# A change to a kernel

A Trainium2 kernel in raw Bass. Each change is traced through the code before it is run; then its result is given, and at the end why.

## The inputs

From the reference program:

~~~python
D_MODEL = 1024
BATCH = 1
SEQ = 256
DEPTH = 2
GRID_W = 64
CTX_LEN = 256
NA_HEAD_DIM = 64
NA_HEADS = (D_MODEL // 2) // NA_HEAD_DIM
NA_WIDTH = NA_HEADS * NA_HEAD_DIM
NA_KH = 8
NA_KW = 16
ML_HEAD_DIM = 128
ML_HEADS = (D_MODEL // 2) // ML_HEAD_DIM
ML_WIDTH = ML_HEADS * ML_HEAD_DIM
ML_CHUNK = 128
ML_GATE_CAP = 15.0
AB_IN_WIDTH = 3 * NA_WIDTH + 4 * ML_WIDTH + 4 * ML_HEADS
RW_HEAD_DIM = 64
RW_HEADS = D_MODEL // RW_HEAD_DIM
RW_DECAY_LORA = 64
RW_AAA_LORA = 64
RW_GATE_LORA = 160
RW_GN_EPS = 64e-5
D_FF = 4 * D_MODEL
ROPE_BASE = 10000.0
NORM_EPS = 1e-6
N_EVEN = (DEPTH + 1) // 2
N_ODD = DEPTH // 2
BLOCK = 128
D_FF_2 = 2816
EPS = 1e-6
SB_HEADS = 8
SB_HEAD_DIM = 64
SB_WIDTH = SB_HEADS * SB_HEAD_DIM
SG_GROUPS = 8
SG_GROUP_DIM = 64
SG_WIDTH = SG_GROUPS * SG_GROUP_DIM
SG_CHUNK = 128
EVEN_IN = 3 * SB_WIDTH + 2 * SG_WIDTH
EVEN_MIX = SB_WIDTH + SG_WIDTH
MLA_HEADS = 16
MLA_NOPE = 64
MLA_ROPE = 32
MLA_QK = MLA_NOPE + MLA_ROPE
MLA_V = 64
MLA_Q_LORA = 512
def setup_inputs(seed=0):
    out = dict(first_inputs(seed))
    for name, value in second_inputs(seed + 1).items():
        if name != "x":
            out[name + "_2"] = value
    return out
def setup_inputs(seed=0):
    import zlib
    import numpy as np
    out = dict(_drawn_inputs(seed))
    spreads = {}
    factors = {'na_q_norm': 8.0,
     'na_k_norm': 8.0,
     'na_rpb': 8.0,
     'ml_head_norm': 8.0,
     'rw_w1': 8.0,
     'rw_w2': 8.0,
     'rw_a0': 7.715,
     'rw_lnx_w': 6.427,
     'rw_lnx_b': 8.0,
     'ffn_pre_norm_2': 5.851,
     'mix_norm_2': 4.069,
     'sgu_ln_gain_2': 8.0,
     'sgu_ln_bias_2': 8.0,
     'mla_q_lora_gain_2': 8.0,
     'mla_kv_lora_gain_2': 8.0,
     'mla_q_gain_2': 8.0,
     'mla_k_gain_2': 8.0,
     'xmem_norm_2': 8.0,
     'xmem_mem_norm_2': 8.0,
     'xmem_q_gain_2': 8.0,
     'xmem_k_gain_2': 8.0,
     'ffn_post_norm_2': 7.003}
    for name, (base, spread) in spreads.items():
        noise = np.random.default_rng([zlib.crc32(name.encode()), seed]).standard_normal(out[name].shape)
        drawn = base * np.exp(spread * noise) if base else spread * noise
        out[name] = jnp.asarray(drawn.astype(out[name].dtype))
    for name, factor in factors.items():
        out[name] = (out[name] * factor).astype(out[name].dtype)
    return out
~~~

## The kernel

This version passes the check below. Parts that the changes do not touch are left out, as marked.

~~~python
from contextlib import ExitStack
import numpy as np
import concourse.bass as bass
from concourse import mybir
ALU = mybir.AluOpType
ACT = mybir.ActivationFunctionType
F32 = mybir.dt.float32
F32R = mybir.dt.float32r
I32 = mybir.dt.int32
AX = mybir.AxisListType
P = 128
T = 256
# ... lines 13 to 27 left out
    col, key = np.arange(P)[:, None] % GRID_W, np.arange(GRID_W)[None, :]
# ... lines 29 to 46 left out
        before = s64 > t64 if z == 0 else s64 < t64
# ... lines 48 to 81 left out
    def wait_ge(self, sem, value):
        if self.passed.get(sem.name, 0) < value:
            self.eng.wait_ge(sem, value)
            self.passed[sem.name] = value
def bidir_dual_stack(nc, a, out, scratch_mod, scratch_rpb, noted):
    const_at, n_const = constant_columns()
    with ExitStack() as ctx:
        def sb(name, shape, dt=F32):
            return ctx.enter_context(nc.sbuf_tensor(name, shape, dt))
        sems, count, now, stages, own, tiles = {}, {}, {}, {}, {}, {}
        def sem(name):
            if name not in sems:
                sems[name] = ctx.enter_context(nc.semaphore(name))
            return sems[name]
        def stage(side, name):
            stages[side.name] = name
# ... lines 98 to 102 left out
        def up(side, event=None):
            name = f"{stages[side.name]}_by_{side.name}"
            own[side.name] = (add(name, 1, event), count[name])
            return own[side.name][0], 1
# ... lines 107 to 110 left out
        def when(event):
            if noted is None:
                return sem("uncounted"), 1
            name, value = noted[event]
            return sem(name), value
        def also(event, same):
            now[event] = now[same]
        def bank(b, tile):
            last, tiles[b] = tiles.get(b), tile
            return (sem("setup_by_pe"), 0) if last is None else when(("read", last))
        x = sb("x", [P, 2, D])
        cx = sb("cx", [P, 2, D])
        sc2 = sb("sc2", [P, 3, 512])
# ... lines 124 to 142 left out
        psum = ctx.enter_context(nc.psum_tensor("psum", [P, 8, 512], F32))
# ... lines 144 to 146 left out
        def area(at, *shape, rounded=False):
            n = int(np.prod(shape))
            v = (arena_parts if rounded else arena)[:, at:at + n]
            if len(shape) == 1:
                return v
            names = "abcde"[:len(shape)]
            return v.rearrange(f"p ({' '.join(names)}) -> p {' '.join(names)}",
                               **{k: s for k, s in zip(names[1:], shape[1:])})
# ... lines 155 to 240 left out
        AHEAD = {}
        for key, names, n in (("mlp0", mlp_slabs("mlp0"), 1), ("mlp0c", mlp_slabs("mlp0c"), 1),
                              ("mlp1", mlp_slabs("mlp1"), 1), ("pre0", ffn_slabs("pre0"), 1), ("sbg", sbg_slabs, 1),
                              ("mem0", mem_slabs(0), 1), ("post0", ffn_slabs("post0"), 1),
                              ("pre1", ffn_slabs("pre1"), 1), ("mem1", mem_slabs(1), 1),
                              ("post1", ffn_slabs("post1"), 1)):
# ... lines 247 to 255 left out
        def high_act(act, name, halves=(0, 1)):
# ... lines 257 to 261 left out
            for h in halves:
                k = slice(4 * h, min(4 * h + 4, rows))
                nc.scalar.copy(high_view(name)[:, k, :], raw_view(name)[:, k, :]).then_inc(*up(act, ("high", name, h)))
        def low_dve(dve, name, h):
            stage(dve, "split")
            k = slice(4 * h, min(4 * h + 4, slab_rows(name)))
            dve.wait_ge(*when(("high", name, h)))
            nc.vector.tensor_tensor(low_view(name)[:, k, :], raw_view(name)[:, k, :],
                                    high_view(name).bitcast(F32)[:, k, :], ALU.subtract)\
                .then_inc(*up(dve, ("low", name, h)))
# ... lines 272 to 281 left out
        def rows3_pe(pe, name, lhs, kt, n_total, banks, tiles=(0, 1), first=0, key=None, hidden=None):
            stage(pe, "rows")
            for n in range(first, n_total // 512):
                for k0 in range(0, kt, 8):
                    w = (name, n, k0 // 8)
                    nk = min(8, kt - k0)
                    for t in range(2):
                        b = banks[(2 * (n - first) + t) % 4]
                        if k0 == 0:
                            pe.wait_ge(*bank(b, (name, n, tiles[t])))
# ... lines 292 to 301 left out
                        if k0 + nk == kt and t == 0:
                            ins.then_inc(*up(pe, (name, "full", n, tiles[t])))
                    if k0 + nk == kt:
                        ins.then_inc(*up(pe, (name, "full", n, tiles[1])))
# ... lines 306 to 316 left out
        def norm_act(act, key, src, needs=()):
# ... lines 318 to 359 left out
        PLUS = {"L0m": (0, 0, 3), "C0m": (0, 1, 3), "L1a": (1, 0, 0), "C1a": (1, 1, 0), "L1m": (1, 0, 3)}
        GAINS = {"pre": "ffn_pre", "mix": "mix", "xx": "xmem", "post": "ffn_post"}
# ... lines 362 to 369 left out
        def norm_rows(key, t):
            if key == "C0m":
                return area(4096 + 1024 * t, 1024)
            if key == "L1a":
                return area(11264 + 1024 * t, 1024)
            return sc[:, 2 * t:2 * t + 2, :].rearrange("p a b -> p (a b)")
# ... lines 376 to 382 stand in the diff
            s = norm_stat(act, key)
            nc.scalar.activation(sc[:, 4 + n, :], norm_tile(key, t)[:, 512 * n:512 * n + 512], ACT.Square,
                                 scale=D ** -0.5, accum_out=s[:, 2 * t + n:2 * t + n + 1]).then_inc(*up(act, (key, "squares", n, t)))
            act.wait_ge(*latest(act))
        def norm_rstd_pool(pool, key, t):
            stage(pool, "norm")
# ... lines 389 to 397 left out
        def norm_tile_dve(dve, key, t):
            stage(dve, "norm")
            s = norm_stat(None, key)
            if key in PLUS and t == 0:
                layer, v, i = PLUS[key]
                nc.vector.tensor_scalar(plus_column(key), mcol(layer, v, i + 1), 1.0, None, ALU.add)\
                    .then_inc(*up(dve, (key, "scale")))
            dve.wait_ge(*when((key, "rstd", t)))
            for n in range(2):
                c = slice(512 * n, 512 * n + 512)
                nc.vector.tensor_scalar(norm_rows(key, t)[:, c], norm_tile(key, t)[:, c], s[:, 6 + t:7 + t], None,
                                        ALU.mult).then_inc(*up(dve, (key, "normed", t) if n else (key, "half normed", t)))
        def norm_turn_pe(pe, key):
            stage(pe, "norm")
            norm_stat(None, key)
            for t in range(2):
                rows = norm_rows(key, t)
                for k in range(KT):
                    pe.wait_ge(*when((key, "half normed" if k < 4 else "normed", t)))
                    if t == 0 and k % 2 == 0:
                        pe.wait_ge(*bank(norm_bank(key, k // 2), (key, k // 2)))
                    at = 256 * (k % 2) + 128 * t
                    ins = nc.tensor.transpose(psum[:, norm_bank(key, k // 2), at:at + 128],
                                              rows[:, 128 * k:128 * k + 128], ident)
                    if t and k % 2:
                        ins.then_inc(*up(pe, (key, "turned", k // 2)))
        def norm_out_act(act, key):
            stage(act, "norm")
            scale, shift, dest = norm_form(key)
            off = 256 if key[0] == "C" else 0
            if key in PLUS:
                act.wait_ge(*when((key, "scale")))
            for k in range(KT):
                b = k // 2
                if dest is None and b % 2 == 0:
                    continue
                act.wait_ge(*when((key, "turned", b)))
                src_ = psum[:, norm_bank(key, b), 256 * (k % 2):256 * (k % 2) + 256]
                to = hT[:, k, off:off + 256] if dest is None else dest[0][:, k, :]
                if shift is None:
                    ins = nc.scalar.activation(to, src_, ACT.Copy, scale=scale[:, k:k + 1])
                else:
                    ins = nc.scalar.activation(to, src_, ACT.Identity, bias=shift[:, k:k + 1], scale=scale[:, k:k + 1])
                if dest is not None:
                    ins.then_inc(*up(act, (key, "high", k)))
                else:
                    ins.then_inc(*up(act, ((key, "part"), k)))
                    if k % 2:
                        also(("read", (key, b)), ((key, "part"), k))
        def norm_out_dve(dve, key):
            stage(dve, "norm")
            scale, shift, dest = norm_form(key)
            off = 256 if key[0] == "C" else 0
            for k in range(KT):
                b = k // 2
                if dest is None and b % 2:
                    continue
                src_ = psum[:, norm_bank(key, b), 256 * (k % 2):256 * (k % 2) + 256]
                if dest is None:
                    dve.wait_ge(*when((key, "turned", b)))
                    to = hT[:, k, off:off + 256]
                    if shift is None:
                        ins = nc.vector.tensor_scalar(to, src_, scale[:, k:k + 1], None, ALU.mult)
                    else:
                        ins = nc.vector.tensor_scalar(to, src_, scale[:, k:k + 1], shift[:, k:k + 1], ALU.mult, ALU.add)
                elif shift is None:
                    dve.wait_ge(*when((key, "high", 2 * b + 1)))
                    ins = nc.vector.scalar_tensor_tensor(dest[1][:, k, :], src_, scale[:, k:k + 1],
                                                         dest[0].bitcast(F32)[:, k, :], ALU.mult, ALU.subtract)
                else:
                    dve.wait_ge(*when((key, "high", 2 * b + 1)))
                    full = sc2[:, k % 2, 0:256]
                    nc.vector.tensor_scalar(full, src_, scale[:, k:k + 1], shift[:, k:k + 1], ALU.mult, ALU.add)\
                        .then_inc(*up(dve))
                    dve.wait_ge(*latest(dve))
                    ins = nc.vector.tensor_tensor(dest[1][:, k, :], full, dest[0].bitcast(F32)[:, k, :], ALU.subtract)
                ins.then_inc(*up(dve, ((key, "part"), k)))
                if k % 2:
                    also(("read", (key, b)), ((key, "part"), k))
            dve.wait_ge(*when((key, "turned", 3)))
# ... lines 478 to 537 left out
        def first_high_act(act):
            stage(act, "norm")
            for k in range(KT):
                act.wait_ge(*when(("first", k)))
                nc.scalar.copy(ab_high_x[:, k, :], hT[:, k, :]).then_inc(*up(act, ("first high", k)))
        def rows_pe(pe, name, lhs, tiles, kt, n_total, banks, needs=(), only=None, each=None):
# ... lines 544 to 547 left out
            for n in range(0, n_total, 512):
# ... lines 549 to 553 left out
                for k0 in range(0, kt, 8):
# ... lines 555 to 565 left out
                            ins.then_inc(*up(pe, (name, "full", n // 512, tile)))
                    if k0 + nk == kt:
                        ins.then_inc(*up(pe, (name, "full", n // 512, tiles[-1])))
# ... lines 569 to 571 left out
        def rows_bank(name, n, i, tiles, banks):
            return banks[(n * len(tiles) + i) % len(banks)]
# ... lines 574 to 618 left out
        def bias_pool(pool):
            stage(pool, "bias")
            pool.wait_ge(*when(("dma", "rpb")))
# ... lines 622 to 624 left out
            pool.wait_ge(*when(("dma", "rpb rows")))
# ... lines 626 to 630 left out
            pool.wait_ge(*when(("dma", "bias")))
            pool.wait_ge(*when(("dma", "const rest")))
# ... lines 633 to 637 left out
        def setup_pe(pe):
            pe.wait_ge(*when(("dma", "const")))
            for i, (rows, ev) in enumerate(((ROWS_A, "vec_a"), (ROWS_B, "vec_b"))):
                pe.wait_ge(*when(("dma", ev)))
# ... lines 642 to 648 left out
                nc.vector.tensor_copy(col[:, 0:n], psum[:, i, 0:n]).then_inc(*up(dve, ("read", ("vec", i))))
# ... lines 650 to 658 left out
        def ada_matmuls(pe, part):
# ... lines 660 to 664 left out
            pe.wait_ge(*when(("dma", f"ada_b {part}")))
            pe.wait_ge(*when(("dma", "const")))
# ... lines 667 to 688 left out
        def ada_rows_act(act, part):
            stage(act, "ada")
            act.wait_ge(*when(("ada", "full", part)))
            nc.scalar.copy(ada_groups, psum[:, ADA_BANK[part], :]).then_inc(*up(act, ("read", ("ada", part))))
# ... lines 693 to 708 left out
        def ada_sum_act(act, part, b):
# ... lines 710 to 712 left out
            nc.scalar.copy(adab[base:base + 2 * ns, :], psum[0:2 * ns, b, :]).then_inc(*up(act, ("read", ("sum", part))))
# ... lines 714 to 761 left out
        def ab_high_act(act, n, h):
# ... lines 763 to 768 left out
            nc.scalar.copy(ab_high_at(n, h), ab_raw(n, h)).then_inc(*up(act, ("ab high", n, h)))
# ... lines 770 to 783 left out
        def ab_in_pe(pe):
            stage(pe, "ab")
            for i, n in enumerate(AB_ORDER):
                for h in range(1 if n == 7 else 2):
                    pe.wait_ge(*when(("ab low", n, h)))
                    high, low = ab_high_at(n, h), ab_low(n, h)
                    if n == 7:
                        pe.wait_ge(*bank(4, "gates"))
# ... lines 792 to 795 left out
                        ins.then_inc(*up(pe, ("gates", "full")))
# ... lines 797 to 914 left out
        def att_pe(pe, key, units, needs=(), queue=None, each=0, every=1):
# ... lines 916 to 948 left out
        def att_dve(dve, key, units, scale, probs=True, after_first=(), mem_after={}, rows=None):
# ... lines 950 to 981 left out
            def normalise(i):
# ... lines 983 to 990 left out
                nc.vector.tensor_scalar(sc2[:, i % 2, 0:n], sc[:, 2 + i % 2, 0:n], ri, None, ALU.mult).then_inc(*up(dve, (key, "probs", i)))
# ... lines 992 to 1002 left out
        def att_act(act, key, units, scale, needs=(), rows=None):
# ... lines 1004 to 1025 left out
        def att_probsT(act, key, units, i):
# ... lines 1027 to 1030 left out
            nc.scalar.copy(sc[:, 4 + i % 2, 0:n], psum[:, 2 + i % 2, 0:n]).then_inc(*up(act, (key, "probsT", i)))
# ... lines 1032 to 1034 left out
        def out_high_act(act, name, k, n):
# ... lines 1036 to 1038 left out
            nc.scalar.copy(out_high[:, k:k + n, :], hT[:, k:k + n, 0:256]).then_inc(*up(act, (name, "high", k + n - 1)))
# ... lines 1040 to 1052 left out
        def att_out(act, key, units, i):
            u = units[i]
            act.wait_ge(*when((key, "out", i)))
            for j, ((vs, part), dst) in enumerate(zip(u["v"], u["dst"])):
                w = dst.shape[0]
                nc.scalar.copy(dst, psum[part:part + w, 4 + i % 2, P * j:P * j + P]).then_inc(*up(act, ("read", (key, "o", i)) if j == len(u["v"]) - 1 else None))
# ... lines 1059 to 1104 left out
        def gates_act(act):
            stage(act, "gates")
            act.wait_ge(*when("gatecol"))
            act.wait_ge(*when(("dma", "rpb rows")))
            act.wait_ge(*when(("gates", "full")))
            for g in range(4):
                rows = slice(32 * g, 32 * g + 4)
                nc.scalar.activation(capped[g], psum[rows, 4, :], ACT.Tanh, bias=stat[rows, 204:205],
                                            scale=1 / 15.0).then_inc(*up(act, ("read", "gates") if g == 3 else None))
# ... lines 1114 to 1124 left out
        def gates_dve(dve):
            stage(dve, "gates")
            dve.wait_ge(*when(("dma", "gate_b")))
# ... lines 1128 to 1170 left out
        def decay_act(act):
# ... lines 1172 to 1177 left out
            nc.scalar.activation(ge[0:4], ge[0:4], ACT.Exp, scale=-1.0).then_inc(*up(act, "gate rows"))
            act.wait_ge(*latest(act))
        def decay_pe(pe):
            stage(pe, "decay")
            pe.wait_ge(*when("gate rows"))
            pe.wait_ge(*bank(1, "gate columns"))
# ... lines 1184 to 1194 left out
            ins.then_inc(*up(pe, "gate columns full"))
        def decay_out_dve(dve):
            dve.wait_ge(*when("gate columns full"))
            nc.vector.tensor_copy(sc2[:, 2, 0:160], psum[:, 1, 0:160]).then_inc(*up(dve, ("read", "gate columns")))
            dve.wait_ge(*latest(dve))
            nc.vector.tensor_scalar(sc2[:, 2, 0:32], sc2[:, 2, 0:32], -1.0, None, ALU.mult).then_inc(*up(dve, "minus i"))
# ... lines 1201 to 1324 left out
        def ml_pool(pool):
            stage(pool, "ml")
            pool.wait_ge(*when("v ones"))
            pool.wait_ge(*when(("read", "gate columns")))
# ... lines 1329 to 1352 left out
                    nc.vector.tensor_tensor(y, psum[:, b, 0:128], y, ALU.add).then_inc(*up(dve, ("read", ("ml", "P", i, z))))
                else:
                    nc.vector.tensor_copy(y, psum[:, b, 0:128]).then_inc(*up(dve, ("read", ("ml", "P", i, z))))
# ... lines 1356 to 1439 left out
        def merge_pe(pe):
            stage(pe, "merge")
            for t in range(4):
                pe.wait_ge(*when(("merge", "gated", t)))
                pe.wait_ge(*bank(t, ("merge", t)))
# ... lines 1445 to 1457 stand in the diff
            stage(dve, "gated")
            dve.wait_ge(*when((name, "full", n, t)))
            dst = (x if t < 2 else cx)[:, t % 2, 512 * n:512 * n + 512]
            tmp = sc2[:, 0, :]
            nc.vector.tensor_tensor(tmp, psum[:, b, :], gates[t // 2][:, 512 * n:512 * n + 512], ALU.mult).then_inc(*up(dve, ("read", (name, n, t))))
            dve.wait_ge(*latest(dve))
            nc.vector.tensor_tensor(dst, dst, tmp, ALU.add).then_inc(*up(dve, (name, "added", n, t)))
            dve.wait_ge(*latest(dve))
# ... lines 1466 to 1469 left out
        def cat_high_act(act):
            stage(act, "cat")
            act.wait_ge(*when(("mlT", "full", 7)))
            nc.scalar.copy(cat_high[0], hT[:, 0:4, :]).then_inc(*up(act, "cat high"))
# ... lines 1474 to 1480 left out
        def ab_out_high_act(act, n, h):
            stage(act, "ab_out split")
            act.wait_ge(*when(("slab", slab_at[("ab_out", n, 0)])))
            act.wait_ge(*when("gate columns full"))
# ... lines 1485 to 1488 left out
            nc.scalar.copy(ab_out_high[n, h], ab_out_half(raw_view, n, h)).then_inc(*up(act, ("ab_out high", n, h)))
# ... lines 1490 to 1519 left out
        gates_m = (area(8192, 1024), area(9216, 1024))
        c_parts = [hT_parts[:, :, 256 * q:256 * q + 256] for q in range(2)]
        def mlp_pe(pe, name, src, tiles, key):
            stage(pe, "mlp")
            for kind, n, g in MLP_ORDER:
                w = (f"{name}_{kind}", n, g)
                if kind == "up" and n == 0:
# ... lines 1527 to 1542 left out
                    if name == "mlp0":
                        norm_turn_pe(pe, "C0m")
                        stage(pe, "mlp")
                elif kind == "up":
                    for unit in (2 * n, 2 * n + 1):
# ... lines 1548 to 1557 left out
                                                           src[q][:, k, :], start=(k == 0 and i == 0),
                                                           stop=(k == 7 and i == 2))
# ... lines 1560 to 1565 stand in the diff
                            pe.wait_ge(*bank(b, (name + "_down", n, tiles[t])))
                        for k in range(8):
# ... lines 1568 to 1574 left out
                        if g == 3 and t == 0:
                            ins.then_inc(*up(pe, (name + "_down", "full", n, tiles[0])))
                    if g == 3:
                        ins.then_inc(*up(pe, (name + "_down", "full", n, tiles[1])))
                        also(("used", slab_at[w]), (name + "_down", "full", n, tiles[1]))
# ... lines 1580 to 1598 left out
        def mlp_dve(dve, name, following=()):
            names = mlp_slabs(name)
            low_slabs(dve, names[len(AHEAD[name]):2])
            for m, (kind, n, g) in enumerate(MLP_ORDER):
                if kind == "up":
                    stage(dve, "mlp")
                    for unit in (2 * n, 2 * n + 1):
                        g_, at = unit // 4, 2 * (unit % 4)
                        t = sc[:, unit % 2, :]
                        high, low = [v[:, at:at + 2, :].rearrange("p a b -> p (a b)") for v in hid_groups[g_ % 2]]
                        dve.wait_ge(*when((name, "relu", unit)))
                        nc.vector.scalar_tensor_tensor(t, psum[:, unit % 4, :], 0.0, t, ALU.max, ALU.mult)\
                            .then_inc(*up(dve, ("read", (name, unit))))
                        dve.wait_ge(*latest(dve))
                        if g_ >= 2:
                            dve.wait_ge(*when(("used", slab_at[(name + "_down", 1, g_ - 2)])))
                        nc.vector.tensor_copy(high, t).then_inc(*up(dve))
                        dve.wait_ge(*latest(dve))
                        nc.vector.tensor_tensor(low, t, high.bitcast(F32), ALU.subtract)\
                            .then_inc(*up(dve, (name, "hidden", unit)))
                    if name == "mlp0" and n == 0:
                        norm_out_dve(dve, "C0m")
                if m + 2 < len(names):
                    for h in range(2):
                        low_dve(dve, names[m + 2], h)
            low_slabs(dve, following)
        KAPPA = float(np.exp(-0.5))
# ... lines 1626 to 1631 stand in the diff
        VS = area(14336, 8, 8, 64)
        gT = area(18432, 8, 256)
        g2_sb = area(20480, 2, 1024)
# ... lines 1635 to 1640 left out
        sc2f = sc2[:, :, :].rearrange("p a b -> p (a b)")
# ... lines 1642 to 1676 left out
        MU = dict(r=0, w=1, k=2, v=3, a=4, g=5)
        HH = (slice(0, 64), slice(64, 128))
        chunk_start = cst("select4", P)
# ... lines 1680 to 1690 stand in the diff
                .then_inc(landing("g2a"), 16)
            nc.gpsimd.dma_start(g2_sb[0:32, 1, :], a["rw_g2"][0, 128:160])\
                .then_inc(landing("g2b"), 16)
            pool.wait_ge(*when(("C1a", "normed", 1)))
            nc.gpsimd.dma_start(a2_sb, a["rw_a2"][0].rearrange("z r d -> (z r) d"))\
                .then_inc(landing("a2"), 16)
        def values_sp(sp):
            for n in range(2):
                for t in range(4):
                    sp.wait_ge(*when(("rw", "mix used", 5)))
# ... lines 1701 to 1706 left out
        def mix_dve(dve):
            h = hTf.rearrange("p (g t) -> p g t", t=256)
            def shift(half):
                stage(dve, "mix")
                for k in range(KT):
                    dve.wait_ge(*when(((("L1a", "C1a")[half], "part"), k)))
# ... lines 1713 to 1719 left out
            def mix(i):
                stage(dve, "mix")
                m = MIXES[i]
                if i >= 2:
                    dve.wait_ge(*when(("rw", "mix used", i - 2)))
# ... lines 1725 to 1736 stand in the diff
                mix(i)
            nc.vector.tensor_scalar(one_ka, colA[:, ROWS_A["k_a"]:ROWS_A["k_a"] + 8], -1.0, 1.0,
# ... lines 1739 to 1743 left out
            dve.wait_ge(*latest(dve))
            nc.vector.memset(chunks(chunk_start)[:, :, 0:1], 0.0).then_inc(*up(dve))
# ... lines 1746 to 1756 stand in the diff
                    for j, n in enumerate((128,) if m != "g" else (128, 32)):
                        pe.wait_ge(*bank(j, (name, j)))
                        for k in range(KT):
                            ins = nc.tensor.matmul(psum[0:n, j, 0:w], s[:, k, P * j:P * j + n], x_[:, k, 0:w],
                                                   start=(k == 0), stop=(k == 7))
# ... lines 1762 to 1783 stand in the diff
                        for j in range(4):
                            pe.wait_ge(*bank(j, ("rw_" + m, n, j)))
                            for k in range(KT):
                                ins = nc.tensor.matmul(psum[:, j, 0:w], s[:, k, P * j:P * j + P], x_[:, k, 0:w],
                                                       start=(k == 0), stop=(k == 7))
# ... lines 1789 to 1794 stand in the diff
                    for n in range(2):
                        for t in range(4):
                            stage(pe, "proj")
                            s = slab(pe, ("rw_v", n, 0))
                            pe.wait_ge(*bank(v_bank(n, t), ("rw_v", n, t)))
                            for k in range(KT):
                                ins = nc.tensor.matmul(psum[:, v_bank(n, t), :], x_[:, k, P * t:P * t + P], s[:, k, :],
# ... lines 1802 to 1808 left out
                    also(("rw", "mix used", i), ("rw_v", "full", 1, 3))
        def v_bank(n, t):
            return 5 + (4 * n + t) % 3
        def values_act(act, n, t):
            stage(act, "proj")
            act.wait_ge(*when(("rw", "mixed", 5)))
            act.wait_ge(*when(("rw_v", "full", n, t)))
            nc.scalar.copy(v_rows[n][:, t, :], psum[:, v_bank(n, t), :]).then_inc(*up(act, ("read", ("rw_v", n, t))))
# ... lines 1817 to 1825 left out
        def proj_act(act):
            for i, m in enumerate(MIXES):
                stage(act, "proj")
                if m in "wa":
                    act.wait_ge(*when(((m + "1", 0, 0), "full", 0)))
                    act.wait_ge(*when(("C1a", "normed", 1)))
# ... lines 1832 to 1834 left out
                elif m == "g":
                    name = ("g1", 0, 0)
                    for j, n in enumerate((128, 32)):
                        act.wait_ge(*when((name, "full", j)))
                        nc.scalar.activation(sc2[0:n, 0, 256 * j:256 * j + 256], psum[0:n, j, 0:256],
# ... lines 1840 to 1856 stand in the diff
        EARLY = 17
        OFF32, OFF64 = 6, 7
# ... lines 1859 to 1889 left out
        def prep_pe(pe, f, tick):
# ... lines 1891 to 1893 left out
            if f == 0 and tick == EARLY - TICKS:
                pe.wait_ge(*when(("dma", "w2")))
                pe.wait_ge(*when(("dma", "a2")))
# ... lines 1897 to 1923 left out
        def prep_act(act, f, tick):
# ... lines 1925 to 1927 left out
            if tick == -7 and f == 0:
                act.wait_ge(*when("rw columns"))
                act.wait_ge(*when(("rw", "mix used", 4)))
# ... lines 1931 to 1961 left out
        def prep_dve(dve, f, tick):
# ... lines 1963 to 1965 left out
            if tick == -7:
                if f == 0:
                    dve.wait_ge(*when(("rw", "mix used", 4)))
# ... lines 1969 to 1972 left out
                nc.vector.tensor_scalar(kk, kT[:, f, :], colr("k_k", f), None, ALU.mult).then_inc(*up(dve))
# ... lines 1974 to 2018 left out
            if tick in (10, 15):
                z = tick // 15
                if f == 1 and z:
                    dve.wait_ge(*when(("dma", "VS")))
# ... lines 2023 to 2164 left out
        def walk_pe(pe, f, hop):
# ... lines 2166 to 2168 left out
            if f == 0 and hop == 0:
                pe.wait_ge(*when(("dma", "VS")))
# ... lines 2171 to 2219 left out
        def walk_act(act, f, hop):
# ... lines 2221 to 2230 left out
            for z in range(2):
                if part == 0:
                    act.wait_ge(*when(("W", "full", f, i, z)))
                    nc.scalar.copy(Wt[z], walk_tile(z, 0)).then_inc(*up(act, ("W", "out", f, i, z)))
                    also(("read", ("W", f, i, z)), ("W", "out", f, i, z))
                if part == 1:
# ... lines 2237 to 2240 left out
                    nc.scalar.copy(Ut[z], walk_tile(z, 1)).then_inc(*up(act, ("U", "out", f, i, z)))
# ... lines 2242 to 2319 left out
        def readout_dve(dve, f, step):
# ... lines 2321 to 2350 left out
                nc.vector.tensor_tensor(o, o, psum[:, 4, 256:512], ALU.add).then_inc(*up(dve, ("read", ("y", f))))
            if step == 8:
                dve.wait_ge(*when(("read", ("y", f))))
                nc.vector.tensor_tensor(o, o, gT[:, f, :], ALU.mult).then_inc(*up(dve, ("rw gated", f)))
# ... lines 2355 to 2397 left out
            return 1 + tick % 2 if tick < 20 else 1
        def gain(name, layer=0, n=8):
# ... lines 2400 to 2405 stand in the diff
                    dve.wait_ge(*when((name, "full", n, i)))
                    b = rows_bank(name, n, i, range(2), banks)
# ... lines 2408 to 2420 stand in the diff
        hid_parts = [area(at, 22, 256, rounded=True) for at in (0, 5632)]
        def swiglu_pe(pe, key):
# ... lines 2423 to 2455 left out
        def swiglu_dve(dve, key, following=(), norm=None):
# ... lines 2457 to 2486 left out
        def even_pool(pool):
            stage(pool, "even")
            pool.wait_ge(*when(("pre0_down", "added", 1, 1)))
# ... lines 2490 to 2502 left out
        def even_in_pe(pe):
# ... lines 2504 to 2522 left out
            pe.wait_ge(*when(("dma", "sgu w")))
# ... lines 2524 to 2528 left out
        def even_in_act(act):
# ... lines 2530 to 2532 left out
            for n in range(2):
                stage(act, "even")
                for j in range(4):
                    act.wait_ge(*when(("sbg", "full", n, j)))
                    nc.scalar.copy((eq, ek)[n][:, j, :], psum[:, j, 0:256]).then_inc(*up(act, ("read", ("sbg", n, j))))
# ... lines 2538 to 2546 left out
        def even_gate_dve(dve):
# ... lines 2548 to 2562 left out
            dve.wait_ge(*when(("dma", "ln gain")))
            dve.wait_ge(*when(("dma", "ln bias")))
# ... lines 2565 to 2587 left out
            for t in range(2):
                dve.wait_ge(*when(("mixed", "full", t)))
# ... lines 2590 to 2600 left out
        def even_gate_pe(pe, queue):
# ... lines 2602 to 2605 left out
            for t in range(2):
                pe.wait_ge(*bank(2 + t, ("mixed", t)))
# ... lines 2608 to 2610 left out
                ins.then_inc(*up(pe, ("mixed", "full", t)))
# ... lines 2612 to 2704 left out
        def rstd_pool(pool, v, width, before, event, eps=EPS):
# ... lines 2706 to 2718 left out
        def angles_dve(dve):
            stage(dve, "angles")
            dve.wait_ge(*when(("dma", "positions")))
# ... lines 2722 to 2781 left out
        def mla_act(act):
            stage(act, "mla")
            act.wait_ge(*when(("pre1_down", "full", 1, 1)))
            for n in range(2):
                for t in range(2):
                    act.wait_ge(*when(("mla_in", "full", n, t)))
                    w = 512 if n == 0 else 288
                    nc.scalar.copy((cq, ckv)[n][:, t, :], psum[:, 2 * n + t, 0:w]).then_inc(*up(act, ("read", ("mla_in", n, t))))
# ... lines 2790 to 2803 left out
        def mla_dve(dve):
# ... lines 2805 to 2847 left out
            dve.wait_ge(*when(("dma", "q_gain")))
            dve.wait_ge(*when(("dma", "k_gain")))
# ... lines 2850 to 2898 left out
        def mem_high_act(act):
            stage(act, "mem")
            for half_ in range(2):
                act.wait_ge(*when(("read", ("xm0", 2 * half_ + 1))))
                nc.scalar.copy(mem_high[half_], hT[:, 4 * half_:4 * half_ + 4, 256:512]).then_inc(*up(act, ("mem high", half_)))
# ... lines 2904 to 2941 left out
            nc.vector.tensor_copy(xvm[l][:, i, n, :], psum[:, 6 + i, 256:512]).then_inc(*up(dve, ("read", (f"xkv{l}", n, i))))
# ... lines 2943 to 2977 left out
                    nc.vector.tensor_scalar(dst, src, colB[:, at:at + 1], None, ALU.mult).then_inc(*up(dve, ("read", (f"xT{l}", i))))
# ... lines 2979 to 3015 left out
        def _(eng):
# ... lines 3017 to 3035 left out
            for n in range(2):
                for t in range(2):
                    sp.wait_ge(*when(("post1_down", "added", n, t)))
# ... lines 3039 to 3042 left out
        def _(eng):
# ... lines 3044 to 3072 left out
            ab_out_pe(pe, 1, 0)
            ab_out_pe(pe, 1, 1)
# ... lines 3075 to 3081 stand in the diff
                prep_pe(pe, 1, tick - TICKS)
            rw_o = rw_o_matmuls(pe)
# ... lines 3084 to 3087 left out
            norm_turn_pe(pe, "L1m")
            mlp_pe(pe, "mlp1", x_parts, (0, 1), "L1m")
            norm_turn_pe(pe, "pre0")
            swiglu_pe(pe, "pre0")
            norm_turn_pe(pe, "mix0")
# ... lines 3093 to 3120 left out
        def _(eng):
# ... lines 3122 to 3146 left out
            for key in ("L0m", "C0m"):
                for t in range(2):
                    squares_act(act, key, "ab_out", 0, t)
            act.wait_ge(*when(("ab_out half", 1)))
            high_ahead(act, "mlp0")
            for t in range(2):
                squares_act(act, "L0m", "ab_out", 1, t)
            norm_out_act(act, "L0m")
            for t in range(2):
                squares_act(act, "C0m", "ab_out", 1, t)
            mlp_act(act, "mlp0")
            high_ahead(act, "mlp0c")
            for n in range(2):
# ... lines 3160 to 3169 stand in the diff
                prep_act(act, 1, tick - TICKS)
            for f in range(9):
                slot_act(act, f)
            act.wait_ge(*when(("rw gated", 7)))
            high_ahead(act, "mlp1")
            for n in range(2):
                for t in range(2):
                    squares_act(act, "L1m", "rw_o", n, t)
            norm_out_act(act, "L1m")
            mlp_act(act, "mlp1")
            high_ahead(act, "pre0")
            for n in range(2):
                for t in range(2):
                    squares_act(act, "pre0", "mlp1_down", n, t)
            norm_out_act(act, "pre0")
# ... lines 3185 to 3240 left out
        def _(eng):
# ... lines 3242 to 3263 left out
            for tag in ("gate a0", "gate a1"):
                dve.wait_ge(*when(("dma", tag)))
            for t in range(4):
                gated_row_dve(dve, "ab_out", 0, t, ab_out_bank[0][t], gates_a)
            low_slabs(dve, AHEAD["mlp0"])
            for t in range(2):
                gated_row_dve(dve, "ab_out", 1, t, ab_out_bank[1][t], gates_a)
                norm_tile_dve(dve, "L0m", t)
            norm_out_dve(dve, "L0m")
            for t in (2, 3):
                gated_row_dve(dve, "ab_out", 1, t, ab_out_bank[1][t], gates_a)
                norm_tile_dve(dve, "C0m", t - 2)
# ... lines 3276 to 3283 stand in the diff
            for tick in range(EARLY, TICKS):
                near_dve(dve, 0, tick)
# ... lines 3286 to 3291 left out
            gated_rows_dve(dve, "rw_o", range(2), [0, 1, 2, 3], gates_r, ("gate r",), {0: "L1m"})
            low_dve(dve, AHEAD["mlp1"][0], 0)
# ... lines 3294 to 3301 stand in the diff
            even_gate_dve(dve)
            stick_dve(dve)
            mem_norm_dve(dve, 0, 0)
            add_rows_dve(dve, "sbg_out", [4, 5, 6, 7], 1.0, AHEAD["mem0"], "xx0")
            norm_out_dve(dve, "xx0")
# ... lines 3307 to 3311 left out
            add_rows_dve(dve, "xo0", [4, 5, 6, 7], 1.0, AHEAD["post0"], "post0")
            norm_out_dve(dve, "post0")
            swiglu_dve(dve, "post0", AHEAD["pre1"], "pre1")
            norm_out_dve(dve, "pre1")
# ... lines 3316 to 3334 left out
        def _(eng):
# ... lines 3336 to 3347 left out
            pool.wait_ge(*when(("dma", "mod 1")))
            pool.wait_ge(*when(("dma", "mod 2")))
# ... lines 3350 to 3432 left out
~~~

## The check

Each version is built for the chip and then run in the instruction-level simulator with its race detector on. The run must end, and the outputs must be finite and agree with the reference within bounds. A version can fail by a data race, a semaphore race, a deadlock, NaN or inf, wrong values, a read of memory that it has not written, or a refusal by the build. The simulator fills memory that was never written with NaN and refuses most reads of bytes that still belong to an earlier tile.

## Change 1, to the kernel above

~~~diff
--- before.py
+++ after.py
@@ -376,7 +376,7 @@
         def norm_tile(key, t):
             return (cx if key[0] == "C" else x)[:, t, :]
         def norm_bank(key, b):
-            return b + 4
+            return b if key == "L1a" else b + 4
         def squares_act(act, key, name, n, t):
             stage(act, "norm")
             act.wait_ge(*when((name, "added", n, t + 2 if key[0] == "C" else t)))
@@ -1445,13 +1445,15 @@
                 for h in range(4):
                     ins = nc.tensor.transpose(psum[:, t, P * h:P * h + P], hs[:, t, h, :], ident)
                 ins.then_inc(*up(pe, ("merge", "turned", t)))
-        def gated_rows_dve(dve, name, tiles, banks, gates, tags, norm={}):
+        def gated_rows_dve(dve, name, tiles, banks, gates, tags, norm={}, split=None):
             stage(dve, "gated")
             for event in [("dma", tag) for tag in tags]:
                 dve.wait_ge(*when(event))
             for n in range(2):
                 for i, t in enumerate(tiles):
                     gated_row_dve(dve, name, n, t, rows_bank(name, n, i, tiles, banks), gates)
+                    if split is not None and i == 0:
+                        low_dve(dve, split, n)
                     if n and t in norm:
                         norm_tile_dve(dve, norm[t], t % 2)
         def gated_row_dve(dve, name, n, t, b, gates):
@@ -1560,6 +1562,9 @@
                         ins.then_inc(*up(pe, (name, "full", unit)))
                     also(("used", slab_at[w]), (name, "full", 2 * n + 1))
                 else:
+                    if (name, n, g) == ("mlp0c", 1, 3):
+                        norm_turn_pe(pe, "L1a")
+                        stage(pe, "mlp")
                     for t in range(2):
                         b = 4 + 2 * n + t
                         if g == 0:
@@ -1626,6 +1631,7 @@
         LNS = 65536.0
         shifted = area(0, 16, 256)
         mixed = (area(4096, 8, 512), area(14336, 8, 512))
+        g_mixed = area(11264, 8, 256)
         v_rows = (area(20480, 4, 512), area(2560, 4, 512))
         rT = area(8192, 8, 256)
         kT = area(10240, 8, 512)
@@ -1680,11 +1686,13 @@
         def colr(name, i):
             at = ROWS_A[name] + i
             return colA[:, at:at + 1]
+        def mixed_at(i):
+            return mixed[i % 2] if i else g_mixed
         def mix_width(m):
             return 256 if m in "rg" else 512
         def rw_pool(pool):
             stage(pool, "rw")
-            pool.wait_ge(*when(("mlp0c_down", "added", 1, 3)))
+            pool.wait_ge(*when(("mlp0c_down", "full", 1, 3)))
             nc.gpsimd.dma_start(w2_sb, a["rw_w2"][0].rearrange("z r d -> (z r) d"))\
                 .then_inc(landing("w2"), 16)
             nc.gpsimd.dma_start(g2_sb[:, 0, :], a["rw_g2"][0, 0:128])\
@@ -1725,12 +1733,20 @@
                 w = mix_width(m)
                 for k in range(KT):
                     s = shifted[:, 2 * k:2 * k + 2, :].rearrange("p a b -> p (a b)")
-                    nc.vector.scalar_tensor_tensor(mixed[i % 2][:, k, 0:w], s[:, 0:w], colr("mu", 8 * MU[m] + k),
+                    nc.vector.scalar_tensor_tensor(mixed_at(i)[:, k, 0:w], s[:, 0:w], colr("mu", 8 * MU[m] + k),
                                                           hT[:, k, 0:w], ALU.mult, ALU.add).then_inc(*up(dve, ("rw", "mixed", i)))
+            def rows(n, i):
+                gated_row_dve(dve, "mlp0c_down", n, 2 + i, rows_bank("mlp0c_down", n, i, (2, 3), UP_BANKS), gates_m)
+            rows(0, 0)
+            rows(0, 1)
+            norm_out_dve(dve, "L1a")
             shift(0)
             mix(0)
+            rows(1, 0)
+            rows(1, 1)
+            norm_tile_dve(dve, "C1a", 0)
+            mix(1)
             norm_tile_dve(dve, "C1a", 1)
-            mix(1)
             norm_out_dve(dve, "C1a")
             shift(1)
             for i in range(2, 6):
@@ -1746,11 +1762,25 @@
             dve.wait_ge(*latest(dve))
             nc.vector.memset(epsc[:, 1:2], 0.5 * float(np.log(LNS))).then_inc(*up(dve, "rw columns"))
             dve.wait_ge(*latest(dve))
+        def gate_pe(pe):
+            pe.wait_ge(*when(("sig g", 1)))
+            pe.wait_ge(*when(("dma", "g2a")))
+            pe.wait_ge(*when(("dma", "g2b")))
+            for f in range(8):
+                b = 2 + f // 2
+                if f % 2 == 0:
+                    pe.wait_ge(*bank(b, ("g2", b)))
+                o = psum[:, b, 256 * (f % 2):256 * (f % 2) + 256]
+                nc.tensor.matmul(o, g2_sb[:, 0, P * f:P * f + P], sc2[:, 0, 0:256], start=True, stop=False)
+                ins = nc.tensor.matmul(o, g2_sb[0:32, 1, P * f:P * f + P], sc2[0:32, 0, 256:512],
+                                       start=False, stop=True)
+                if f % 2:
+                    ins.then_inc(*up(pe, ("g2", "full", b)))
         def proj_pe(pe):
             stage(pe, "proj")
             for i, m in enumerate(MIXES):
                 pe.wait_ge(*when(("rw", "mixed", i)))
-                x_, w = mixed[i % 2], mix_width(m)
+                x_, w = mixed_at(i), mix_width(m)
                 if m in "wag":
                     name = (m + "1", 0, 0)
                     s = slab(pe, name)
@@ -1762,22 +1792,6 @@
                         ins.then_inc(*up(pe, (name, "full", j)))
                     also(("used", slab_at[name]), (name, "full", j))
                     also(("rw", "mix used", i), (name, "full", j))
-                    if m == "g":
-                        norm_turn_pe(pe, "C1a")
-                        stage(pe, "proj")
-                        pe.wait_ge(*when(("sig g", 1)))
-                        pe.wait_ge(*when(("dma", "g2a")))
-                        pe.wait_ge(*when(("dma", "g2b")))
-                        for f in range(8):
-                            b = 2 + f // 2
-                            if f % 2 == 0:
-                                pe.wait_ge(*bank(b, ("g2", b)))
-                            o = psum[:, b, 256 * (f % 2):256 * (f % 2) + 256]
-                            nc.tensor.matmul(o, g2_sb[:, 0, P * f:P * f + P], sc2[:, 0, 0:256], start=True, stop=False)
-                            ins = nc.tensor.matmul(o, g2_sb[0:32, 1, P * f:P * f + P], sc2[0:32, 0, 256:512],
-                                                   start=False, stop=True)
-                            if f % 2:
-                                ins.then_inc(*up(pe, ("g2", "full", b)))
                 elif m in "rk":
                     for n in range(2):
                         s = slab(pe, ("rw_" + m, n, 0))
@@ -1789,6 +1803,10 @@
                             ins.then_inc(*up(pe, ("rw_" + m, "full", n, j)))
                         also(("used", slab_at[("rw_" + m, n, 0)]), ("rw_" + m, "full", n, 3))
                     also(("rw", "mix used", i), ("rw_" + m, "full", 1, 3))
+                    if m == "r":
+                        gate_pe(pe)
+                        norm_turn_pe(pe, "C1a")
+                        stage(pe, "proj")
                 else:
                     prep_pe(pe, 0, -7)
                     prep_pe(pe, 0, -5)
@@ -1840,17 +1858,18 @@
                                                     ACT.Sigmoid).then_inc(*up(act, ("read", (name, j))))
                         act.wait_ge(*latest(act))
                         also(("sig g", j), ("read", (name, j)))
-                    norm_out_act(act, "C1a")
-                    stage(act, "proj")
-                    for b in range(2, 6):
-                        act.wait_ge(*when(("g2", "full", b)))
-                        nc.scalar.copy(gT[:, 2 * b - 4:2 * b - 2, :].rearrange("p a b -> p (a b)"), psum[:, b, :]).then_inc(*up(act, ("read", ("g2", b))))
                 elif m in "rk":
                     w = mix_width(m)
                     for n in range(2):
                         for j in range(4):
                             act.wait_ge(*when(("rw_" + m, "full", n, j)))
                             nc.scalar.copy({"r": rT, "k": kT}[m][:, 4 * n + j, :], psum[:, j, 0:w]).then_inc(*up(act, ("read", ("rw_" + m, n, j))))
+                    if m == "r":
+                        for b in range(2, 6):
+                            act.wait_ge(*when(("g2", "full", b)))
+                            nc.scalar.copy(gT[:, 2 * b - 4:2 * b - 2, :].rearrange("p a b -> p (a b)"), psum[:, b, :])\
+                                .then_inc(*up(act, ("read", ("g2", b))))
+                        norm_out_act(act, "C1a")
         TICKS = 24
         WALK_ORDER = [(z, WALK[z][i]) for i in range(8) for z in range(2)]
         GRAM_TICK = (3, 4, 6, 7, 9, 10, 12, 13, 15, 16, 18, 19, 21, 22, 24, 25)
@@ -2400,6 +2419,8 @@
             at = ROWS_B[name] + n * layer
             return colB[:, at:at + n]
         def add_rows_dve(dve, name, banks, scale, split=(), norm=None):
+            halves = [(slab_name, h) for slab_name in split for h in range(2)]
+            cut = len(halves) - (1 if split and split[-1][0] != name else 0)
             stage(dve, "add")
             for n in range(2):
                 for i in range(2):
@@ -2408,13 +2429,15 @@
                     dst = x[:, i, 512 * n:512 * n + 512]
                     nc.vector.scalar_tensor_tensor(dst, psum[:, b, :], scale, dst, ALU.mult, ALU.add).then_inc(*up(dve, (name, "added", n, i)))
                     also(("read", (name, n, i)), (name, "added", n, i))
+                    if (n, i) == (1, 0):
+                        for slab_name, h in halves[cut:]:
+                            low_dve(dve, slab_name, h)
                     if n and norm is not None:
                         norm_tile_dve(dve, norm, i)
-                        stage(dve, "add")
+                    stage(dve, "add")
                 if n == 0:
-                    for slab_name in split:
-                        for h in range(2):
-                            low_dve(dve, slab_name, h)
+                    for slab_name, h in halves[:cut]:
+                        low_dve(dve, slab_name, h)
                     stage(dve, "add")
             dve.wait_ge(*latest(dve))
         UP_BANKS = [4, 5, 6, 7]
@@ -3075,7 +3098,6 @@
             norm_turn_pe(pe, "L0m")
             mlp_pe(pe, "mlp0", x_parts, (0, 1), "L0m")
             mlp_pe(pe, "mlp0c", c_parts, (2, 3), "C0m")
-            norm_turn_pe(pe, "L1a")
             proj_pe(pe)
             for tick in range(EARLY, TICKS):
                 near_pe(pe, 0, tick)
@@ -3160,10 +3182,11 @@
                 for t in range(2):
                     squares_act(act, "L1a", "mlp0_down", n, t)
             mlp_act(act, "mlp0c")
-            for n in range(2):
-                for t in range(2):
-                    squares_act(act, "C1a", "mlp0c_down", n, t)
+            for t in range(2):
+                squares_act(act, "C1a", "mlp0c_down", 0, t)
             norm_out_act(act, "L1a")
+            for t in range(2):
+                squares_act(act, "C1a", "mlp0c_down", 1, t)
             proj_act(act)
             first_prep_act(act)
             for tick in range(EARLY, TICKS):
@@ -3276,8 +3299,6 @@
             mlp_dve(dve, "mlp0", AHEAD["mlp0c"])
             gated_rows_dve(dve, "mlp0_down", (0, 1), UP_BANKS, gates_m, ("gate m0", "gate m1"), {0: "L1a", 1: "L1a"})
             mlp_dve(dve, "mlp0c")
-            gated_rows_dve(dve, "mlp0c_down", (2, 3), UP_BANKS, gates_m, (), {2: "C1a"})
-            norm_out_dve(dve, "L1a")
             mix_dve(dve)
             for tick in range(EARLY - TICKS, EARLY):
                 prep_dve(dve, 0, tick)
@@ -3294,8 +3315,9 @@
             norm_tile_dve(dve, "L1m", 1)
             low_dve(dve, AHEAD["mlp1"][0], 1)
             norm_out_dve(dve, "L1m")
-            mlp_dve(dve, "mlp1", AHEAD["pre0"])
-            gated_rows_dve(dve, "mlp1_down", range(2), [4, 5, 6, 7], gates_m, ("gate n",), {0: "pre0", 1: "pre0"})
+            mlp_dve(dve, "mlp1")
+            gated_rows_dve(dve, "mlp1_down", range(2), [4, 5, 6, 7], gates_m, ("gate n",), {0: "pre0", 1: "pre0"},
+                           AHEAD["pre0"][0])
             norm_out_dve(dve, "pre0")
             swiglu_dve(dve, "pre0", AHEAD["sbg"], "mix0")
             norm_out_dve(dve, "mix0")
~~~

### Trace

1. The hunks in order:
- `norm_bank`: L1a moves to PSUM banks 0-3.
- `gated_rows_dve`: gains `split`, which adds `low_dve` calls.
- `mlp_pe`: L1a transposes now precede mlp0c's down matmul (1,3).
- `g_mixed`: new view, arena columns 11264..13311.
- `rw_pool`: waits for `full` of (1,3), not `added`.
- `mix_dve`: takes over mlp0c's gated rows, `norm_out_dve(L1a)` and C1a's tile 0; `mixed_at` is used.
- `proj_pe`: gate matmuls move to `gate_pe` after r, and the C1a transposes follow them.
- `proj_act`: gT copies and `norm_out_act(C1a)` also move after r.
- `add_rows_dve`: one low half may be deferred.
- Engine bodies: the standalone L1a turn goes, C1a squares split around `norm_out_act(L1a)`, and pre0's low split moves into the gated rows.

2. L1a banks. The up units read `psum[:, unit % 4, :]`, banks 0-3, while down uses `b = 4 + 2 * n + t`, banks 4-7, of which 6-7 are still accumulating. Does an L1a transpose break an open group? Banks 0-3 are disjoint from 4-7, so no flag clear reaches them. `pe.wait_ge(*bank(norm_bank(key, k // 2), ...))` waits for the final up units' reads (units 12-15 if 16 units). DVE makes those reads before the final hidden tiles, so the wait is met. Act takes odd b and DVE even b, each after `("turned", b)`.

3. Is hT free for L1a's output? `c_parts` comes from `hT_parts`, read last by mlp0c's up matmuls. The transposes need those units read, and the Trainium skill's tensor-engine page states that matmuls start and complete in program order. A turned event therefore follows every earlier up and down matmul, and the write to hT columns 0..255 is ordered.

4. Shift and mix while down (1,3) runs. Trip: `rows(0,0)`, `rows(0,1)`, L1a out, then `shift(0)` writes arena 0..4095 and `mix(0)` writes 11264..13311. PE may still read `hid_groups[1]` for g=3. Does that group lie in either range? Its definition is left out. The second range held L1a's norm rows throughout mlp0c, so no hidden tile can be live there. The transposes of those rows are covered by `dve.wait_ge(*when((key, "turned", 3)))`. For 0..4095, C0m's rows at 4096..6143 and `g_mixed` avoiding `mixed[0]` (4096..8191) fit group 1 lying above 4096, with group 0 below. Group 0's last reader, down (1,2), precedes the transposes if the order is by g. No printed line shows an overlap; the placement stays a residue.

5. `rows` indices: `rows_bank(name, n, i, (2,3), UP_BANKS)` gives 4,5 for n=0 and 6,7 for n=1, equal to the PE's `b`. `UP_BANKS` is bound before the closure is called. The events remain `("read", ("mlp0c_down", n, 2 + i))`. `gates_m`, columns 8192..10239, is intact until rT, which Act writes only after its squares have waited for `added` (1,3).

6. sc2 slot 0: `tmp = sc2[:, 0, :]` is now written by `rows(1,*)` after `mix(0)`, and Act's sigmoid for g writes the same slot. Can Act reach the sigmoid first? Before `proj_act`, Act runs `squares_act(act, "C1a", "mlp0c_down", 1, t)` for t=0,1, waiting for `added` (1,2) and (1,3). Each add follows its tmp write and reads it, so both uses are finished. Afterwards neither C1a's hT path nor r's copies write slot 0 before `gate_pe` reads it.

7. Buffers of the mixes. i=0 uses `g_mixed`; i=1 uses 14336..18431 after `rows(1,1)`, hence after down (1,3) is full; i=2 uses `mixed[0]` after mix used 0; i=4 reuses it after mix used 2. kT, 10240..14335, overlaps `g_mixed`, but Act writes kT after k's matmuls, which follow g's on PE. `mix_width` gives 256 for g, matching the shape 8 by 256 and `x_[:, k, 0:w]`.

8. Moved gate matmuls, banks: g1 in 0,1; r in 0-3 twice; g2 in 2-5; C1a in 4-7. g2's bank 2 waits for r's read (1,2); bank 4 waits for mlp0c_down (0,2). C1a's bank 4 waits for `("read", ("g2", 4))`; bank 6 for mlp0c_down (1,2). Act's order is r copies, g2 copies, C1a out; PE's is r, g2, C1a turn. Every wait points backwards, so no cycle. DVE's `norm_out_dve(C1a)` then waits only for those transposes, and `mix(2)` follows it while PE waits for it later. The removed block's waits on sig g, g2a and g2b all reappear in `gate_pe`.

9. C1a normalisation: the rstd for tile 0 needs squares of n=0 and n=1. Act does n=1 after L1a's out, whose DVE part precedes `rows(1,*)`; no loop. Its rows lie in sc 0-3, squares in sc 4-5. Tile 1 after `mix(1)` needs nothing from mix. `plus_column` and the stat columns of L1a and C1a already coexisted, because the former order wrote C1a's before L1a's output.

10. `rw_pool`: g2_sb occupies 20480..22527; with `full` (1,3) every mlp0c matmul has finished. DVE's remaining rows touch cx, sc2 and 8192..10239. `w2_sb`'s address is left out; it cannot sensibly be cx, since normalisation reads cx after the former wait too. a2 still waits for C1a normed 1.

11. `add_rows_dve`: with two halves, `cut` is 1 when the last slab belongs to another name. Half 0 runs after n=0, half 1 after add (1,0). Could PE need half 1 before completing (1,0)? The printed `split` values are slabs of the next block, and same-name slabs are not deferred. Act's copy for half 1 already had to precede any n=1 square in the former order. Empty `split` gives an empty list and cut 0.

12. pre0: `low_dve(dve, split, n)` covers halves 0 and 1 at n=0 and 1. Act's `high_ahead(act, "pre0")` precedes squares that wait on these rows, so the wait is met. `gated_row_dve` resets the stage after "split". AHEAD's count is 1 here, as its loop prints.

13. Weighing: the riskiest new access is `shift(0)` into 0..4095 beside down (1,3); the turned wait closes it for earlier hidden tiles, with group 1's address unprinted. Next is tmp against the sigmoid, closed by the n=1 squares. No printed line yields a fault, so the forecast is that the version ends with right values.

Verdict before the run: it passes the check (chance of passing: 77 in 100).

### Result

The version passed the check. It also gave the right result on a Trainium2 chip.

## Why change 1 passed

A near version deadlocked:

~~~text
DeadlockException: Deadlock detected!
simulate(): machine quiescent with 51 timeline(s) still parked — deadlock:
  core 0 I-18281: parked on SemWait { wait: SyncWait { sync_type: semaphore, id: 158, ant_name: Some("split_by_dve"), wait_mode: sem_ge_imm, wait_value: Some(228), wait_reg: None }, receive_overhead_ns: 29 }
  core 0 I
~~~

From that version to this one:

~~~diff
--- before.py
+++ after.py
@@ -2421,4 +2421,5 @@
         def add_rows_dve(dve, name, banks, scale, split=(), norm=None):
             halves = [(slab_name, h) for slab_name in split for h in range(2)]
+            cut = len(halves) - (1 if split and split[-1][0] != name else 0)
             stage(dve, "add")
             for n in range(2):
@@ -2430,5 +2431,5 @@
                     also(("read", (name, n, i)), (name, "added", n, i))
                     if (n, i) == (1, 0):
-                        for slab_name, h in halves[-1:]:
+                        for slab_name, h in halves[cut:]:
                             low_dve(dve, slab_name, h)
                     if n and norm is not None:
@@ -2436,5 +2437,5 @@
                     stage(dve, "add")
                 if n == 0:
-                    for slab_name, h in halves[:-1]:
+                    for slab_name, h in halves[:cut]:
                         low_dve(dve, slab_name, h)
                     stage(dve, "add")
~~~

The easiest break was deferring a split half past the first add of the second column half in `add_rows_dve`. That add follows `dve.wait_ge(*when((name, "full", n, i)))`. If the deferred half belongs to the same product, the PE needs it to finish `(name, "full", 1, 0)`, while DVE makes it only after that event.

The line that prevents this is `cut = len(halves) - (1 if split and split[-1][0] != name else 0)`. A last slab of the same `name` is made wholly after n=0; only a slab of another product loses one half to the later point.

The near version used `halves[-1:]` for every caller and parked on `split_by_dve` at 228. `low_dve` sets `stage(dve, "split")`, and `up` names the semaphore `f"{stages[side.name]}_by_{side.name}"`, so the wait is for a low half that DVE had not made. The message does not print the instruction, so the PE as waiter is likely. The caller with a same-name slab, and the PE's wait on the low half, are left out.

The L1a transposes ahead of down (1,3) hold through banks 0-3 beside 4-7.

The trace in hindsight. The forecast was right. Step 11 decided it: it asked whether PE needs the deferred half first and closed on "same-name slabs are not deferred", which the near version's deadlock confirms. Step 11 knew only the two printed callers, with `AHEAD["mem0"]` and `AHEAD["post0"]`, whose slab lists are left out. Step 4 rested on unprinted addresses of `hid_groups` and on `MLP_ORDER`; step 10 guessed at `w2_sb`; steps 6 and 7 took the order of `MIXES` from the new code; step 2 left its 16 units conditional. The pass, with the race detector on, settles steps 4 and 10 for the simulated schedule, and the chip gave the right result.

To carry over. When a change moves the making of an operand behind a wait on a product's completion, check for every caller whether that operand feeds the same product; here the slab's name against `name` decides.
